# Residual and norm tail: a third residual-row buffer, one shared junk buffer for both squares, and the order of the squares on ScalarE

A Trainium2 kernel in raw Bass, reviewed for correctness before it was run.

## The reference

~~~python
import jax, jax.numpy as jnp
from jax import lax
import numpy as np
D_MODEL = 1024
BATCH = 1
SEQ = 1024
DEPTH = 1
D_FF = 2816
GLA_HEADS = 4
GLA_DK = D_MODEL // 2
GLA_DV = D_MODEL
GLA_HK = GLA_DK // GLA_HEADS
GLA_HV = GLA_DV // GLA_HEADS
GLA_GATE_RANK = 16
GLA_GATE_NORMALIZER = 16.0
GLA_CHUNK = 64
CONV_DIM = D_MODEL
CONV_WIDTH = 31
SPLIT_SIZES = (GLA_DK, GLA_DK, GLA_DV, GLA_GATE_RANK, GLA_DV, 2 * CONV_DIM, 2 * D_MODEL)
SPLIT_POINTS = tuple(int(s) for s in np.cumsum(SPLIT_SIZES)[:-1])
MIX_IN_WIDTH = int(sum(SPLIT_SIZES))
EPS = 1e-6
kernel_name = "hybrid_gla_conformer_conv_macaron"
def rms_norm(x, g):
    x32 = x.astype(jnp.float32)
    y = x32 * lax.rsqrt(jnp.mean(x32 * x32, axis=-1, keepdims=True) + EPS)
    return y.astype(x.dtype) * g
def layer_norm(x, g, b):
    x32 = x.astype(jnp.float32)
    mu = jnp.mean(x32, axis=-1, keepdims=True)
    var = jnp.mean(jnp.square(x32 - mu), axis=-1, keepdims=True)
    return ((x32 - mu) * lax.rsqrt(var + EPS)).astype(x.dtype) * g + b
def swiglu_ffn(h, w_in, w_out):
    gate, up = jnp.split(h @ w_in, 2, axis=-1)
    return (jax.nn.silu(gate) * up) @ w_out
def gla_chunked(q, k, v, log_a):
    B, S, H, HK = q.shape
    HV = v.shape[-1]
    n = S // GLA_CHUNK
    def to_chunks(t):
        return t.reshape(B, n, GLA_CHUNK, H, t.shape[-1]).transpose(1, 0, 3, 2, 4)
    qc, kc, vc = to_chunks(q), to_chunks(k), to_chunks(v)
    bc = jnp.cumsum(to_chunks(log_a), axis=-2)
    causal = jnp.tril(jnp.ones((GLA_CHUNK, GLA_CHUNK), dtype=bool))[:, :, None]
    def step(state, inp):
        q_, k_, v_, b_ = inp
        diff = b_[..., :, None, :] - b_[..., None, :, :]
        decay = jnp.exp(jnp.where(causal, diff, -jnp.inf))
        attn = jnp.einsum('bhik,bhjk,bhijk->bhij', q_, k_, decay)
        o = jnp.einsum('bhij,bhjv->bhiv', attn, v_) + jnp.einsum('bhik,bhkv->bhiv', q_ * jnp.exp(b_), state)
        b_last = b_[..., -1:, :]
        k_dec = k_ * jnp.exp(b_last - b_)
        state = jnp.exp(b_last[..., 0, :])[..., None] * state + jnp.einsum('bhjk,bhjv->bhkv', k_dec, v_)
        return state, o
    state0 = jnp.zeros((B, H, HK, HV), jnp.float32)
    _, o = lax.scan(step, state0, (qc, kc, vc, bc))
    return o.transpose(1, 0, 3, 2, 4).reshape(B, S, H, HV)
def causal_depthwise_conv(u, w, b):
    y = lax.conv_general_dilated(
        u, w[:, None, :].astype(u.dtype), window_strides=(1,), padding=((CONV_WIDTH - 1, 0),),
        dimension_numbers=('NWC', 'WIO', 'NWC'), feature_group_count=u.shape[-1])
    return y + b
def token_mixer(h, w_mix_in, gla_w_gate_up, gla_b_gate, gla_norm_g, gla_w_proj,
                conv_dw_w, conv_dw_b, conv_ln_g, conv_ln_b, conv_w_proj, w_mix_out):
    B, S, _ = h.shape
    z = h @ w_mix_in
    q, k, v, g_lr, og, cu, gates = jnp.split(z, SPLIT_POINTS, axis=-1)
    q = q.reshape(B, S, GLA_HEADS, GLA_HK).astype(jnp.float32) * (GLA_HK ** -0.5)
    k = k.reshape(B, S, GLA_HEADS, GLA_HK).astype(jnp.float32)
    v = v.reshape(B, S, GLA_HEADS, GLA_HV).astype(jnp.float32)
    gate_logit = (g_lr @ gla_w_gate_up + gla_b_gate).astype(jnp.float32)
    log_a = (jax.nn.log_sigmoid(gate_logit) / GLA_GATE_NORMALIZER).reshape(B, S, GLA_HEADS, GLA_HK)
    o = gla_chunked(q, k, v, log_a)
    o = rms_norm(o, gla_norm_g.astype(jnp.float32)).reshape(B, S, GLA_DV).astype(h.dtype)
    y_gla = (o * jax.nn.silu(og)) @ gla_w_proj
    ua, ub = jnp.split(cu, 2, axis=-1)
    u = ua * jax.nn.sigmoid(ub)
    u = causal_depthwise_conv(u, conv_dw_w, conv_dw_b)
    u = jax.nn.silu(layer_norm(u, conv_ln_g, conv_ln_b))
    y_conv = u @ conv_w_proj
    gate_a, gate_b = jnp.split(jax.nn.sigmoid(gates), 2, axis=-1)
    return (gate_a * y_gla + gate_b * y_conv) @ w_mix_out
def setup_inputs(seed: int = 0) -> dict:
    key = jax.random.key(seed)
    ks = jax.random.split(key, 24)
    f32 = jnp.float32
    L = DEPTH
    def nrm(k, shape, scale):
        return jax.random.normal(k, shape, f32) * scale
    def gain(k, shape):
        return 1.0 + 0.05 * jax.random.normal(k, shape, f32)
    return {
        "x": jax.random.normal(ks[0], (BATCH, SEQ, D_MODEL), f32),
        "ffn1_pre_g": gain(ks[1], (L, D_MODEL)),
        "ffn1_w_in": nrm(ks[2], (L, D_MODEL, 2 * D_FF), D_MODEL ** -0.5),
        "ffn1_w_out": nrm(ks[3], (L, D_FF, D_MODEL), D_FF ** -0.5),
        "ffn1_post_g": gain(ks[4], (L, D_MODEL)),
        "mix_pre_g": gain(ks[5], (L, D_MODEL)),
        "w_mix_in": nrm(ks[6], (L, D_MODEL, MIX_IN_WIDTH), D_MODEL ** -0.5),
        "gla_w_gate_up": nrm(ks[7], (L, GLA_GATE_RANK, GLA_DK), GLA_GATE_RANK ** -0.5),
        "gla_b_gate": nrm(ks[8], (L, GLA_DK), 0.1),
        "gla_norm_g": gain(ks[9], (L, GLA_HV)),
        "gla_w_proj": nrm(ks[10], (L, GLA_DV, D_MODEL), GLA_DV ** -0.5),
        "conv_dw_w": nrm(ks[11], (L, CONV_WIDTH, CONV_DIM), CONV_WIDTH ** -0.5),
        "conv_dw_b": nrm(ks[12], (L, CONV_DIM), 0.02),
        "conv_ln_g": gain(ks[13], (L, CONV_DIM)),
        "conv_ln_b": nrm(ks[14], (L, CONV_DIM), 0.02),
        "conv_w_proj": nrm(ks[15], (L, CONV_DIM, D_MODEL), CONV_DIM ** -0.5),
        "w_mix_out": nrm(ks[16], (L, D_MODEL, D_MODEL), D_MODEL ** -0.5),
        "mix_post_g": gain(ks[17], (L, D_MODEL)),
        "ffn2_pre_g": gain(ks[18], (L, D_MODEL)),
        "ffn2_w_in": nrm(ks[19], (L, D_MODEL, 2 * D_FF), D_MODEL ** -0.5),
        "ffn2_w_out": nrm(ks[20], (L, D_FF, D_MODEL), D_FF ** -0.5),
        "ffn2_post_g": gain(ks[21], (L, D_MODEL)),
    }
def reference(x, ffn1_pre_g, ffn1_w_in, ffn1_w_out, ffn1_post_g,
              mix_pre_g, w_mix_in, gla_w_gate_up, gla_b_gate, gla_norm_g, gla_w_proj,
              conv_dw_w, conv_dw_b, conv_ln_g, conv_ln_b, conv_w_proj, w_mix_out, mix_post_g,
              ffn2_pre_g, ffn2_w_in, ffn2_w_out, ffn2_post_g):
    for l in range(DEPTH):
        f = swiglu_ffn(rms_norm(x, ffn1_pre_g[l]), ffn1_w_in[l], ffn1_w_out[l])
        x = x + 0.5 * rms_norm(f, ffn1_post_g[l])
        m = token_mixer(rms_norm(x, mix_pre_g[l]), w_mix_in[l], gla_w_gate_up[l], gla_b_gate[l],
                        gla_norm_g[l], gla_w_proj[l], conv_dw_w[l], conv_dw_b[l], conv_ln_g[l],
                        conv_ln_b[l], conv_w_proj[l], w_mix_out[l])
        x = x + rms_norm(m, mix_post_g[l])
        f = swiglu_ffn(rms_norm(x, ffn2_pre_g[l]), ffn2_w_in[l], ffn2_w_out[l])
        x = x + 0.5 * rms_norm(f, ffn2_post_g[l])
    return x
_drawn_inputs = setup_inputs
def setup_inputs(seed=0):
    import zlib
    import numpy as np
    out = dict(_drawn_inputs(seed))
    spreads = {}
    factors = {'conv_dw_b': 2.878, 'conv_ln_b': 5.617, 'ffn2_post_g': 3.473}
    for name, (base, spread) in spreads.items():
        noise = np.random.default_rng([zlib.crc32(name.encode()), seed]).standard_normal(out[name].shape)
        drawn = base * np.exp(spread * noise) if base else spread * noise
        out[name] = __import__('jax').numpy.asarray(drawn.astype(out[name].dtype))
    for name, factor in factors.items():
        out[name] = (out[name] * factor).astype(out[name].dtype)
    return out
~~~

## The kernel before

This version passed the check below.

Parts that the change does not touch are left out, as marked.

~~~python
import concourse.bass as bass
from concourse import mybir
from contextlib import ExitStack
D, SEQ, DFF = 1024, 1024, 2816
HEADS, DK, DV, RANK = 4, 128, 256, 16
TAPS = 31
EPS = 1e-6
P = 128
KT = D // P
TT = SEQ // P
HALF = SEQ // 2
FPAIRS = DFF // P // 2
C_Q, C_K, C_V = 0, HEADS * DK, 2 * HEADS * DK
C_LR = C_V + HEADS * DV
C_OG = C_LR + RANK
C_UA = C_OG + D
C_UB = C_UA + D
C_GA = C_UB + D
C_GB = C_GA + D
V_FFN1, V_MIX, V_FFN2, V_CB, V_LG, V_LB, V_BG, V_GN = 0, 8, 16, 24, 32, 40, 48, 52
VROWS = 54
S_FFN1 = 0
S_LR = S_FFN1 + 2 * FPAIRS
S_HEAD = S_LR + 1
S_GP = S_HEAD + 8 * HEADS
S_CP = S_GP + 4
S_FFN2 = S_CP + 4
S_END = S_FFN2 + 2 * FPAIRS
U_IN0 = 0
U_FFN1 = U_IN0 + 4
U_X = U_FFN1 + 4 * FPAIRS
U_N1B = U_X + 2
U_LR2 = U_N1B + 4
U_HEAD = U_LR2
U_GP = U_HEAD + 16 * HEADS
U_CP = U_GP + 8
# ... lines 37 to 40 left out
G_HEAD = G_FFN1 + 4 + 16 * FPAIRS + 4
G_LN = G_HEAD + 16 * HEADS
G_CP = G_LN + 4
G_FFN2 = G_CP + 16 * 4
H_LG, H_KT, H_LV, H_DIAG, H_ST, H_O, H_OT = 0, 1, 2, 9, 10, 12, 14
# ... lines 46 to 49 left out
O_END = O_FFN2 + 2 * FPAIRS
CPLACE = [0, 1, 2, 5, 6, 7, 3, 4]
GP_KS = [6, 7, 0, 1, 2, 3, 4, 5]
CT_KS = [7, 3, 0, 1, 2, 4, 5, 6]
POOL_TILES = (1, 3, 5)
# ... lines 55 to 59 left out
def build(nc, x, ffn1_pre_g, ffn1_w_in, ffn1_w_out, ffn1_post_g, mix_pre_g, w_mix_in, gla_w_gate_up,
# ... lines 61 to 63 left out
    ACT, ALU = mybir.ActivationFunctionType, mybir.AluOpType
# ... lines 65 to 73 left out
    def scratch(name, shape):
        return nc.dram_tensor(name, shape, F32, kind="Internal").ap()
# ... lines 76 to 81 left out
    with ctx:
        BASE = -(-nc.sbuf_base // 32) * 32
        def at(name, kb, shape, dt=F32):
            return nc.alloc_sbuf_tensor_at(name, shape, dt, offset=BASE + int(kb * 1024))
        XH = at("XH", 0, [P, KT, SEQ], FR)
        XL = at("XL", 32, [P, KT, SEQ], FR)
        w_raw = at("w_raw", 64, [P, 2, KT, 256])
        w_h = at("w_h", 80, [P, 2, KT, 256], FR)
        w_l = at("w_l", 96, [P, 2, KT, 256], FR)
        FACC = at("FACC", 112, [P, TT * D])
        H = at("H", 144, [P, 2, 2, SEQ], FR)
        vec_rows = at("vec_rows", 184, [P, P])
        cw_rows = at("cw_rows", 185, [P, 2, P])
        mask_rows = at("mask_rows", 186, [P, 8, P])
        o_raw = at("o_raw", 160, [P, 2, D])
        o_h = at("o_h", 168, [P, 2, D], FR)
        o_l = at("o_l", 176, [P, 2, D], FR)
        xt = at("xt", 184, [P, 2, D])
        junk_s = [at("junk_s1", 196, [P, D]), at("junk_s2", 200, [P, D])]
        junk_w = [at("junk_w1", 160, [P, D]), at("junk_w2", 164, [P, D])]
        gB = at("gB", 192, [P, D])
        sgt = at("sgt", 196, [P, 2, 512])
        hf = at("hf", 200.25, [P, 2, 512])
        glrT = at("glrT", 112, [RANK, SEQ])
        b_sb = at("b_sb", 116, [P, SEQ])
        q_sb = at("q_sb", 120, [P, SEQ])
        k_sb = at("k_sb", 124, [P, SEQ])
        R = at("R", 128, [P, 3, SEQ])
        ON = at("ON", 128, [P, TT, DV])
        qb = at("qb", 140, [P, SEQ])
        kdT = at("kdT", 144, [P, SEQ])
        v_sb = at("v_sb", 148, [P, TT, DV])
        og = at("og", 156, [P, 2, SEQ])
        S_sb = at("S_sb", 164, [P, TT, DV])
        A_sb = at("A_sb", 172, [P, TT, P])
# ... lines 117 to 121 left out
        CB = at("CB", 144, [P, KT, SEQ])
        OTF = at("OTF", 112, [P, KT - 2, SEQ])
# ... lines 124 to 136 left out
        PU = nc.alloc_psum_tensor("PU", [P, 2, 2, 512], F32)
        PG = nc.alloc_psum_tensor("PG", [P, 2, 1024], F32)
        def sem(name):
            return ctx.enter_context(nc.semaphore(name))
        raw_full = [sem("raw_full0"), sem("raw_full1")]
        w_hi, w_lo = sem("w_hi"), sem("w_lo")
        o_full = [sem("o_full0"), sem("o_full1")]
        o_hi, o_lo = sem("o_hi"), sem("o_lo")
        unit_done = sem("unit_done")
        unit_free = [sem("unit_free0"), sem("unit_free1")]
        g_done = sem("g_done")
        g_free = [sem("g_free0"), sem("g_free1")]
        sg_ready, h_hi, h_lo = sem("sg_ready"), sem("h_hi"), sem("h_lo")
        ident_in, mask_in, const_set, rows_in, rows_zero, cols_ps, cols_ready = [sem(n) for n in (
            "ident_in", "mask_in", "const_set", "rows_in", "rows_zero", "cols_ps", "cols_ready")]
        x_in = [sem(f"x_in{t}") for t in range(TT)]
        x_full = [sem("x_full0"), sem("x_full1")]
        gb_full, sq1, rs1, post_a, x_new = [sem(n) for n in ("gb_full", "sq1", "rs1", "post_a", "x_new")]
        pre_mul, gain_in = sem("pre_mul"), sem("gain_in")
        x_stored = [sem(f"x_stored{t}") for t in range(TT)]
        sq2, rs2, xn_ready, xt_hi, pow_in = [sem(n) for n in ("sq2", "rs2", "xn_ready", "xt_hi", "pow_in")]
        wgu_full, lg_act, la_done, b_done, d_ready, e_ready, t_ready = [sem(n) for n in (
            "wgu_full", "lg_act", "la_done", "b_done", "d_ready", "e_ready", "t_ready")]
        qb_exp, qb_ready, el_ready, state_step, gla_zero = [sem(n) for n in (
            "qb_exp", "qb_ready", "el_ready", "state_step", "gla_zero")]
        o_sq, o_rs, pool_mul, conv_step, conv_free, ot_stored = [sem(n) for n in (
            "o_sq", "o_rs", "pool_mul", "conv_step", "conv_free", "ot_stored")]
        gate_stored = [sem("gate_stored0"), sem("gate_stored1")]
        c_stored = [sem("c_stored0"), sem("c_stored1")]
        ot_full, ot_lo, ct_lo, c_early, c_late, c_sum = [sem(n) for n in (
            "ot_full", "ot_lo", "ct_lo", "c_early", "c_late", "c_sum")]
        m_ready, centred, sq_ready, sq_sum, rs_ready, diag_ready, scaled, c_act, mm_t = [sem(n) for n in (
# ... lines 169 to 175 left out
        def _(sp):
            def raw(s, par, parts):
# ... lines 178 to 182 left out
                for dst, src in parts:
                    sp.dma_start(dst, src).then_inc(raw_full[par], 16)
            def two_blocks(s, par, va, ca, vb, cb):
                raw(s, par, [(w_raw[:, par, :, 0:P], va[:, :, ds(ca, P)]),
                             (w_raw[:, par, :, P:2 * P], vb[:, :, ds(cb, P)])])
            def one_block(s, par, va, ca):
                raw(s, par, [(w_raw[:, par, 0:4, 0:P], va[:, 0:4, ds(ca, P)]),
                             (w_raw[:, par, 4:8, 0:P], va[:, 4:8, ds(ca, P)])])
            def wide(s, par, va, ca):
                raw(s, par, [(w_raw[:, par, 0:4, :], va[:, 0:4, ds(ca, 2 * P)]),
                             (w_raw[:, par, 4:8, :], va[:, 4:8, ds(ca, 2 * P)])])
            def oraw(o, r, v, row):
                if not (isinstance(o, int) and o < 2):
                    sp.wait_ge(o_lo, o - 1)
                sp.dma_start(o_raw[:, r:r + 1, :], v[:, ds(row, 1), :]).then_inc(o_full[r], 16)
            def norm(q0, src, dst, done):
                for a in range(2):
                    sp.dma_start(xt[:, a, :], src[:, a, :]).then_inc(x_full[a], 16)
                for t in range(TT):
                    sp.wait_ge(x_new, q0 + t + 1)
                    sp.dma_start(dst[:, t, :], FACC[:, t * D:(t + 1) * D]).then_inc(done[t], 16)
                    if t + 2 < TT:
                        sp.dma_start(xt[:, t % 2, :], src[:, t + 2, :]).then_inc(x_full[t % 2], 16)
            def load_x(tiles):
                for t in tiles:
                    sp.dma_start(FACC[:, t * D:(t + 1) * D], xv[:, t, :]).then_inc(x_in[t], 16)
            def load_rows(row, vec, n, done):
                sp.dma_start(vec_rows[row:row + n, :], vec[0, :].rearrange("(r c) -> r c", c=P)).then_inc(done, 16)
            load_x(range(1))
            sp.dma_start(ident[:, :], ident_c).then_inc(ident_in, 16)
            load_x(range(1, 3))
            sp.wait_ge(rows_zero, 2)
            load_rows(V_FFN1, ffn1_pre_g, 8, gain_in)
            load_x(range(3, 4))
            two_blocks(S_FFN1, 0, w1v, 0, w1v, DFF)
            for row, vec, n in ((V_MIX, mix_pre_g, 8), (V_FFN2, ffn2_pre_g, 8),
                                (V_CB, conv_dw_b, 8), (V_LG, conv_ln_g, 8), (V_LB, conv_ln_b, 8),
                                (V_BG, gla_b_gate, 4), (V_GN, gla_norm_g, 2)):
# ... lines 221 to 225 left out
            load_x(range(4, TT))
            sp.dma_start(mask_rows[:, :, :], masks_c).then_inc(mask_in, 16)
            def ffn(s0, o0, wv, ov):
                with sp.Fori(1, FPAIRS) as i:
                    for a in range(2):
                        two_blocks(s0 + 2 * i + a, (s0 + a) % 2, wv, (2 * i + a) * P, wv, DFF + (2 * i + a) * P)
                    for a in range(2):
                        oraw(o0 + 2 * i + a, a, ov, 2 * i + a)
            for a in range(2):
                oraw(O_FFN1 + a, a, o1v, a)
            ffn(S_FFN1, O_FFN1, w1v, o1v)
            one_block(S_LR, S_LR % 2, wmv, C_LR)
            one_block(S_HEAD, S_HEAD % 2, wmv, C_OG)
            sp.dma_start(gB[:, :], ffn1_post_g[0, :].partition_broadcast(P)).then_inc(gb_full, 16)
            sp.wait_ge(cols_ready, 4)
            norm(0, xv, x1_d, x_stored)
            def head(h, first):
                s = S_HEAD + 8 * h
                par = [(S_HEAD + j) % 2 for j in range(8)]
                if not first:
                    one_block(s + J_OG0, par[J_OG0], wmv, C_OG + h * DV)
                one_block(s + J_OG1, par[J_OG1], wmv, C_OG + h * DV + P)
                if first:
                    two_blocks(s + J_QK, par[J_QK], wmv, C_Q + h * DK, wmv, C_K + h * DK)
                if first:
                    sp.wait_ge(unit_done, U_LR2)
                else:
                    sp.wait_ge(g_done, G_HEAD + 16 * h - 15)
                sp.dma_start(wgu[:, :], gla_w_gate_up[0, :, ds(h * DK, DK)]).then_inc(wgu_full, 16)
                if not first:
                    two_blocks(s + J_QK, par[J_QK], wmv, C_Q + h * DK, wmv, C_K + h * DK)
# ... lines 257 to 328 left out
                    if i:
                        wide(s, s % 2, wcv, (i + 1) * 2 * P)
                    for a in range(2):
                        oraw(O_CP + 2 * (i + 1) + a, a, omv, 2 * (i + 1) + a)
            for a in range(2):
                two_blocks(S_FFN2 + a, (S_FFN2 + a) % 2, w2v, a * P, w2v, DFF + a * P)
            for a in range(2):
                oraw(O_FFN2 + a, a, o2v, a)
            sp.wait_ge(h_lo, HU_FFN2)
            sp.dma_start(gB[:, :], mix_post_g[0, :].partition_broadcast(P)).then_inc(gb_full, 16)
            norm(8, x1_d, x2_d, x_stored)
            sp.dma_start(gB[:, :], ffn2_post_g[0, :].partition_broadcast(P)).then_inc(gb_full, 16)
            ffn(S_FFN2, O_FFN2, w2v, o2v)
            for t in range(TT):
                sp.wait_ge(x_stored[t], 32)
            norm(16, x2_d, outv, [out_stored] * TT)
            sp.wait_ge(out_stored, 16 * TT)
        @block.tensor
        def _(pe):
            def dense(dst, hi, lo, xh, xl, ks=range(KT), ready=None):
                for n, k in enumerate(ks):
                    if ready and n in ready:
                        pe.wait_ge(*ready[n])
                    pe.matmul(dst, hi(k), xh(k), start=(n == 0), stop=False)
                    pe.matmul(dst, hi(k), xl(k), start=False, stop=False)
                    last = pe.matmul(dst, lo(k), xh(k), start=False, stop=(n == KT - 1))
                return last
            def unit(u, p, s, par, half, nblk, ready=None, ks=range(KT), between=None):
                pe.wait_ge(w_lo, s + 1)
                pe.wait_ge(unit_free[p], u)
                tok = slice(half * HALF, (half + 1) * HALF)
# ... lines 360 to 377 left out
            def out_half(half, n0, o, wait_a, wait_b, fresh, tps=(0, 1)):
                for tp in tps:
                    for a in range(2):
                        if tp == 0:
                            pe.wait_ge(h_lo, (wait_a, wait_b)[a])
                            pe.wait_ge(o_lo, o + a + 1)
                        for t in (0, 1):
                            tok = slice((4 * half + 2 * tp + t) * P, (4 * half + 2 * tp + t + 1) * P)
                            for n in range(2):
                                if a == 0:
                                    g_wait(t, n0 + 2 * tp - (1 if n == 0 and not (fresh and tp == 0) else 0))
                                dst = PG[:, t, n * 512:(n + 1) * 512]
                                col = slice(n * 512, (n + 1) * 512)
# ... lines 391 to 393 left out
                                if a == 1:
                                    last.then_inc(g_done, 1)
            def transposes(banks, free, done, n, p0, half, fps):
                if fps[0] == 0:
                    pe.wait_ge(xn_ready, p0 + 4 * half + 4)
                for fp in fps:
                    pe.wait_ge(free[fp % 2], n // 2 + fp // 2)
                    for fi in range(2):
                        f = 2 * fp + fi
                        for j in range(4):
                            c = (4 * half + j) * D + f * P
                            last = pe.transpose(banks(fp % 2, fi)[:, j * P:(j + 1) * P], FACC[:, c:c + P], ident[:, :])
                    last.then_inc(done, 1)
            def u_transposes(u, p0, half, fps=range(4)):
                transposes(lambda p, b: PU[:, p, b, :], unit_free, unit_done, u, p0, half, fps)
            def g_transposes(g, p0, half, fps):
                transposes(lambda p, b: PG[:, p, b * 512:(b + 1) * 512], g_free, g_done, g, p0, half, fps)
            def filled(free, n):
                return {2 * fp: (free[fp % 2], n // 2 + fp // 2 + 1) for fp in range(4)}
            def ffn(s0, u0, g0, hu0, o0, p0, next_first):
                def parts(i, first=False):
                    s, hu, o, g = s0 + 2 * i, hu0 + 4 * i, o0 + 2 * i, g0 // 2 + 2 + 8 * i
                    def ab(idx, ready=None, between=None):
                        unit(u0 // 2 + 2 * i + idx // 2, idx % 2, s + idx % 2, (s0 + idx) % 2, idx // 2, 2, ready,
                             between=between)
# ... lines 419 to 422 left out
                    return ab, out0, out1
                def rest(ab, out0, out1, ready=None):
                    ab(2, ready)
                    out0((0,))
# ... lines 427 to 551 left out
            with pe.Fori(1, HEADS) as h:
                head(h, False)
            def gp(e, half, between=None):
                ready = {n: (ot_lo, KT * half + n + 1) for n in range(KT)} if e == 0 else None
                unit(U_GP // 2 + e, half, S_GP + e, (S_GP + e) % 2, half, 2, ready, GP_KS, between)
# ... lines 557 to 595 left out
        def _(act):
            A = act.activation
            def hi(par, full, used, nblk=2):
                act.wait_ge(raw_full[par], full)
                if used is not None:
                    act.wait_ge(unit_done, used)
                A(w_h[:, par, :, 0:nblk * P], w_raw[:, par, :, 0:nblk * P], ACT.Copy).then_inc(w_hi, 1)
            def full(s, turns):
                return 32 * (s // 2 + 1) + 32 * turns
            def ohi(i, a, o0, g):
                act.wait_ge(o_full[a], 16 * (o0 // 2 + 1) + 16 * i)
                if not (isinstance(g, int) and g == 0):
                    act.wait_ge(g_done, g)
                A(o_h[:, a, :], o_raw[:, a, :], ACT.Copy).then_inc(o_hi, 1)
            def facc(t):
                return FACC[:, t * D:(t + 1) * D]
            def square1(t, q0, g, junk):
                act.wait_ge(g_free[t % 2], g + 2 * (t % 4 // 2) + 2)
                if q0 + t:
                    act.wait_ge(sq1, q0 + t)
                if t >= 4:
                    act.wait_ge(rs1, q0 + t - 3)
                A(junk[0][:, :], facc(t), ACT.Square, accum_out=st[:, t % 4:t % 4 + 1]).then_inc(sq1, 1)
            def square2(t, p0, junk):
                if p0:
                    act.wait_ge(x_new, p0 - 8 + t + 1)
                else:
                    act.wait_ge(x_in[t], 16)
                if p0 + t:
                    act.wait_ge(sq2, p0 + t)
                A(junk[1][:, :], facc(t), ACT.Square, accum_out=st[:, 12 + t % 4:13 + t % 4]).then_inc(sq2, 1)
            def scale(t, p0):
                act.wait_ge(x_stored[t], 2 * p0)
                act.wait_ge(rs2, p0 + t + 1)
                A(facc(t), facc(t), ACT.Copy, scale=st[:, 20 + t % 4:21 + t % 4]).then_inc(xn_ready, 1)
            def fill(banks, done, n, gain, half):
                for fp in range(4):
                    act.wait_ge(done, n + fp + 1)
                    for fi in range(2):
                        f = 2 * fp + fi
                        A(XH[:, f, half * HALF:(half + 1) * HALF], banks(fp % 2, fi), ACT.Copy,
                          scale=cols[:, gain + f:gain + f + 1]).then_inc(xt_hi, 1)
            def u_fill(u, gain, half):
                fill(lambda p, b: PU[:, p, b, :], unit_done, u, gain, half)
            def g_fill(g, gain, half):
                fill(lambda p, b: PG[:, p, b * 512:(b + 1) * 512], g_done, g, gain, half)
# ... lines 642 to 648 left out
            def ffn(s0, u0, g0, o0, gain, last_turn):
                def ahead(i, a, nblk=2):
                    s = s0 + 2 + a
                    hi(s % 2, full(s, i), u0 + 4 * i + 3 + a, nblk)
                def step(i, after_a0=None):
                    evacuate(i, 0, u0)
                    for r in range(2):
# ... lines 656 to 665 left out
                    step(i)
                i = FPAIRS - 1
                evacuate(i, 0, u0)
                for r in range(2):
                    ohi(i, r, o0, g0 + 4 + 16 * i)
                evacuate(i, 1, u0)
                last_turn(i, lambda a, nblk: ahead(i, a, nblk), g0 // 2 + 2 + 8 * i)
            for t in range(4):
                square2(t, 0, junk_s)
            act.wait_ge(cols_ready, 1)
            hi(0, 32, None)
            u_fill(U_IN0, V_FFN1, 0)
            for t in range(4, 8):
                square2(t, 0, junk_s)
            hi(1, 32, None)
            def ffn1_last(i, ahead, g):
                def s1(t):
                    square1(t, 0, g + 6 * (t // 4), junk_w)
                def s2(t):
                    square2(t, 8, junk_w)
                s1(0), s1(1), s2(0), s1(2), s2(1), s1(3), s2(2), scale(0, 8), scale(1, 8), s2(3), scale(2, 8), scale(3, 8)
                evacuate(i, 2, U_FFN1)
                ahead(0, 1)
                g_fill(G_N1A, V_MIX, 0)
                evacuate(i, 3, U_FFN1)
                ahead(1, 1)
                s1(4), s1(5), s2(4), s1(6), s2(5), scale(4, 8), s1(7), s2(6), scale(5, 8), scale(6, 8), s2(7)
            ffn(S_FFN1, U_FFN1, G_FFN1, O_FFN1, V_FFN1, ffn1_last)
            def to_gate(h, k, half):
                j = J_G0 + k
                act.wait_ge(unit_done, U_HEAD + 16 * h + 2 * j + half + 1)
                if k == 0:
                    act.wait_ge(pool_mul, 8 * h + 7 + half)
                else:
                    act.wait_ge(gate_stored[half], 32 * h + 16)
                A(tmp[:, half, :, :], PU[:, half, :, :], ACT.Sigmoid).then_inc(unit_free[half], 1)
                act.wait_ge(unit_free[half], U_HEAD // 2 + 8 * h + j + 1)
                act.dma_start(gate_d[:, ds(2 * h + k, 1), :, half * HALF:(half + 1) * HALF]
                              .rearrange("a f p t -> p (a f) t"), tmp[:, half, :, :]).then_inc(gate_stored[half], 16)
            def head(h, first):
                u0 = U_HEAD + 16 * h
                g0 = G_HEAD + 16 * h
# ... lines 708 to 721 left out
                def exps(first, last):
                    for m in range(first, last):
                        act.wait_ge(d_ready, 8 * h + m + 1)
                        A(R[:, m % 3, :], R[:, m % 3, :], ACT.Exp, scale=1.0 / 16).then_inc(e_ready, 1)
                if first:
                    to_tmp(J_OG0, 0, 0, 0)
# ... lines 728 to 736 left out
                if first:
                    to_tmp(J_OG0, 1, 1, 0)
                    ahead(J_OG1)
                A(st[:, 28:29], cols[:, ds(V_BG + h, 1)], ACT.Copy).then_inc(lg_act, 1)
                act.wait_ge(lg_act, 4 * h + 1)
                act.wait_ge(g_done, g0 + H_LG + 1)
                A(R[:, 0, :], PG[:, 0, :], ACT.Abs, bias=st[:, 28:29]).then_inc(lg_act, 1)
                act.wait_ge(lg_act, 4 * h + 2)
                A(R[:, 0, :], R[:, 0, :], ACT.Exp, scale=-1.0).then_inc(lg_act, 1)
                act.wait_ge(lg_act, 4 * h + 3)
                A(R[:, 0, :], R[:, 0, :], ACT.Ln, bias=1.0).then_inc(lg_act, 1)
# ... lines 748 to 759 left out
                exps(0, 3)
                A(qb[:, :], b_sb[:, :], ACT.Exp, scale=1.0 / 16).then_inc(qb_exp, 1)
                A(el[:, :], b_sb[:, P - 1:SEQ:P], ACT.Exp, scale=1.0 / 16).then_inc(el_ready, 1)
                ahead(J_V)
                for half in range(2):
# ... lines 765 to 777 left out
                for half in range(2):
                    act.wait_ge(g_done, g0 + H_O + half + 1)
                    for c in range(4):
                        act.wait_ge(o_sq, 8 * h + 4 * half + c)
                        A(junk_o[:, :], PG[:, half, c * DV:(c + 1) * DV], ACT.Square,
                          accum_out=st[:, 4 * half + c:4 * half + c + 1]).then_inc(o_sq, 1)
                    act.wait_ge(o_rs, 2 * h + half + 1)
                    for c in range(4):
# ... lines 786 to 796 left out
            for half in range(2):
                act.wait_ge(unit_done, U_GP - 1 + half)
                for k in GP_KS:
# ... lines 800 to 802 left out
                    else:
                        act.wait_ge(ot_full, 16 * (KT - 2))
                        src = OTF[:, k, half * HALF:(half + 1) * HALF]
                    A(XH[:, k, half * HALF:(half + 1) * HALF], src, ACT.Copy).then_inc(xt_hi, 1)
                if half == 0:
                    to_gate(HEADS - 1, 1, 1)
# ... lines 809 to 828 left out
            for k in range(KT):
# ... lines 830 to 834 left out
                if k == 0:
                    A(vr[:, :, :].rearrange("p a n -> p (a n)"), CB[:, CPLACE[0], :], ACT.Square).then_inc(sq_ready, 1)
                    continue
                if k >= 3:
                    act.wait_ge(sq_sum, k - 2)
                A(sq[:, k % 2, :], CB[:, CPLACE[k], :], ACT.Square).then_inc(sq_ready, 1)
            for half in range(2):
                store_m(2, half)
# ... lines 843 to 868 left out
            hi((S_FFN2 + 1) % 2, full(S_FFN2 + 1, 0), U_CP + 8)
            def s1(t):
                square1(t, 8, G_CP // 2 + 24 + 4 * (t // 4), junk_s)
            def s2(t):
                square2(t, 16, junk_s)
            def sc(t):
# ... lines 875 to 879 left out
            def ffn2_last(i, ahead, g):
                for t in range(4):
                    square1(t, 16, g + 4 * (t // 4), junk_w)
                evacuate(i, 2, U_FFN2)
                evacuate(i, 3, U_FFN2)
                for t in range(4, 8):
                    square1(t, 16, g + 4 * (t // 4), junk_w)
            ffn(S_FFN2, U_FFN2, G_FFN2, O_FFN2, V_FFN2, ffn2_last)
        @block.vector
        def _(dve):
            TT_, STT, TS = dve.tensor_tensor, dve.scalar_tensor_tensor, dve.tensor_scalar
            posts = [0]
            def post(t, q0):
                f = FACC[:, t * D:(t + 1) * D]
                dve.wait_ge(rs1, q0 + t + 1)
                dve.wait_ge(x_full[t % 2], 16 * (q0 // 2 + t // 2 + 1))
                r = st[:, 4 + t % 4:5 + t % 4]
                if t in POOL_TILES:
                    dve.wait_ge(pre_mul, len(POOL_TILES) * q0 // 8 + POOL_TILES.index(t) + 1)
                    STT(f, f, r, xt[:, t % 2, :], ALU.mult, ALU.add).then_inc(x_new, 1)
                    return
                dve.wait_ge(gb_full, 2 * q0 + 16)
                posts[0] += 1
                STT(f, f, r, gB[:, :], ALU.mult, ALU.mult).then_inc(post_a, 1)
                dve.wait_ge(post_a, posts[0])
                TT_(f, f, xt[:, t % 2, :], ALU.add).then_inc(x_new, 1)
            def fill(banks, free, gain, half, hi0):
                for fp in range(4):
                    for fi in range(2):
                        f = 2 * fp + fi
                        dve.wait_ge(xt_hi, hi0 + 8 * half + f + 1)
                        last = STT(XL[:, f, half * HALF:(half + 1) * HALF], banks(fp % 2, fi),
                                   cols[:, gain + f:gain + f + 1], XH[:, f, half * HALF:(half + 1) * HALF],
                                   ALU.mult, ALU.subtract)
                    last.then_inc(free[fp % 2], 1)
            def u_fill(gain, half, hi0):
                fill(lambda p, b: PU[:, p, b, :], unit_free, gain, half, hi0)
            def g_fill(gain, half, hi0):
                fill(lambda p, b: PG[:, p, b * 512:(b + 1) * 512], g_free, gain, half, hi0)
            def add_out(t, g, first=False):
                for n in range(2):
# ... lines 921 to 925 left out
            def hidden(i, idx, u0, hu0):
                p, a, half = idx % 2, idx % 2, idx // 2
                sg0 = hu0 - 8 * (hu0 > HU_CP)
                dve.wait_ge(sg_ready, sg0 + 4 * i + idx + 1)
                TT_(hf[:, p, :], PU[:, p, 1, :], sgt[:, p, :], ALU.mult).then_inc(unit_free[p], 1)
                dve.wait_ge(h_hi, hu0 + 4 * i + idx + 1)
                tok = slice(half * HALF, (half + 1) * HALF)
                TT_(H[:, a, 1, tok], hf[:, p, :], H[:, a, 0, tok], ALU.subtract).then_inc(h_lo, 1)
            def ffn(u0, g0, hu0, gain, hi0, last_turn):
                def rest(i, g):
# ... lines 936 to 952 left out
                last_turn(i, g0 + 4 + 16 * i)
            def scale(t):
                f = FACC[:, t * D:(t + 1) * D]
                dve.wait_ge(rs2, t + 1)
                TS(f, f, st[:, 20 + t % 4:21 + t % 4], None, ALU.mult).then_inc(xn_ready, 1)
            scale(0)
            dve.wait_ge(cols_ps, 1)
# ... lines 960 to 962 left out
            dve.wait_ge(w_hi, 1)
            TT_(w_l[:, 0, :, :], w_raw[:, 0, :, :], w_h[:, 0, :, :], ALU.subtract).then_inc(w_lo, 1)
            dve.wait_ge(cols_ready, 1)
            u_fill(V_FFN1, 0, 0)
# ... lines 967 to 973 left out
            def ffn1_last(i, g):
                def ps(t):
                    post(t, 0)
                def add(t):
                    add_out(t, g + 4 * (t // 4))
                add(0), add(1), ps(0), add(2), ps(1), add(3), ps(2), ps(3)
# ... lines 980 to 992 left out
            with dve.Fori(0, HEADS) as h:
# ... lines 994 to 996 left out
                def minus(m):
# ... lines 998 to 1006 left out
                    TT_(rv[:, :, 1, :], bv[:, :, 1, :], mid, ALU.subtract)
                    TT_(rv[:, :, 0, :], mid, bv[:, :, 0, :], ALU.subtract).then_inc(d_ready, 1)
                def times(m):
                    dve.wait_ge(e_ready, 8 * h + m + 1)
                    r = R[:, m % 3, :]
                    if m == 0:
                        TT_(r, r, k_sb[:, :], ALU.mult).then_inc(t_ready, 1)
                        return
                    n = 1 << (m - 1)
                    rv, qv, kv = [y.rearrange("p (c s n) -> p c s n", s=2, n=n) for y in (r, q_sb[:, :], k_sb[:, :])]
                    TT_(rv[:, :, 1, :], rv[:, :, 1, :], qv[:, :, 1, :], ALU.mult)
                    TT_(rv[:, :, 0, :], rv[:, :, 0, :], kv[:, :, 0, :], ALU.mult).then_inc(t_ready, 1)
                def select(lv):
                    dve.wait_ge(gla_zero, 2)
# ... lines 1021 to 1035 left out
                dve.wait_ge(lg_act, 4 * h + 2)
                TS(R[:, 1, :], PG[:, 0, :], cols[:, ds(V_BG + h, 1)], 0.0, ALU.add, ALU.min).then_inc(g_free[0], 1)
                dve.wait_ge(g_free[0], gf + 1)
                dve.wait_ge(lg_act, 4 * h + 4)
                TT_(R[:, 1, :], R[:, 1, :], R[:, 0, :], ALU.subtract).then_inc(la_done, 1)
                dve.wait_ge(la_done, h + 1)
                for c in range(TT):
# ... lines 1043 to 1053 left out
                dve.wait_ge(qb_exp, h + 1)
                TT_(qb[:, :], qb[:, :], q_sb[:, :], ALU.mult).then_inc(qb_ready, 1)
                dve.wait_ge(g_done, g0 + H_KT + 1)
                minus(3)
# ... lines 1058 to 1089 left out
                def conv(a):
# ... lines 1091 to 1093 left out
                    for w in range(TAPS):
                        for half in range(2):
# ... lines 1096 to 1101 left out
                            else:
                                dve.wait_ge(conv_step, per * (2 * h + a) + n - 1)
                                op = STT(o, src, tap, o, ALU.mult, ALU.add)
                            op.then_inc(conv_step if n < per else conv_free, 1)
                conv(0)
                for d in range(2):
# ... lines 1108 to 1112 left out
            def gated(e, half):
                dve.wait_ge(gt_full[half], 16 * (e + 1))
                if e == 0:
                    m = mt[:, half, :, :]
                    dve.wait_ge(unit_free[half], U_GP // 2 + 1)
                    TT_(m, m, gt[:, half, :, :], ALU.mult).then_inc(m_ready, 1)
                    return
                dve.wait_ge(unit_done, U_GP + 2 * e + half + 1)
                dve.wait_ge(m_stored[half], 16 * e)
                TT_(mt[:, half, :, :], PU[:, half, :, :], gt[:, half, :, :], ALU.mult).then_inc(unit_free[half], 1)
            vrf = vr[:, :, :].rearrange("p a n -> p (a n)")
            def c_tile(k):
# ... lines 1125 to 1127 left out
            for k in (KT - 2, KT - 1):
                dve.wait_ge(c_late, 32)
                dve.wait_ge(c_sum, k - 1)
                TT_(vrf, vrf, c_tile(k), ALU.add).then_inc(c_sum, 1)
            gated(1, 0)
            gated(1, 1)
            def square_sum(k):
                dve.wait_ge(sq_ready, k + 1)
                if k > 1:
                    dve.wait_ge(sq_sum, k - 1)
                TT_(vrf, vrf, sq[:, k % 2, :], ALU.add).then_inc(sq_sum, 1)
            dve.wait_ge(g_done, G_LN + 2)
            for k in range(KT):
                if k < KT - 1:
                    v = c_tile(k).rearrange("p (a n) -> p a n", a=2)
                    TT_(v, v, PG[:, :, 0:512], ALU.subtract).then_inc(centred, 1)
                else:
                    for half in range(2):
                        v = CB[:, CPLACE[k], half * HALF:(half + 1) * HALF]
                        TT_(v, v, PG[:, half, 0:512], ALU.subtract).then_inc(g_free[half], 1)
                if k >= 2:
                    square_sum(k - 1)
            square_sum(KT - 1)
            gated(2, 0)
            dve.wait_ge(g_done, G_LN + 3)
            TS(st[:, 0:TT], PG[:, 0, 0:TT], EPS, None, ALU.add).then_inc(g_free[0], 1)
            gated(2, 1)
            dve.wait_ge(rs_ready, 1)
# ... lines 1156 to 1160 left out
            for k in range(KT):
                TT_(c_tile(k), c_tile(k), PG[:, 1, :], ALU.mult).then_inc(scaled if k < KT - 1 else g_free[1], 1)
            gated(3, 0)
            for half in range(2):
                for n, k in enumerate(CT_KS):
                    tok = slice(half * HALF, (half + 1) * HALF)
                    dve.wait_ge(xt_hi, 48 + 8 * half + n + 1)
                    TT_(XL[:, k, tok], CB[:, CPLACE[k], tok], XH[:, k, tok], ALU.subtract).then_inc(ct_lo, 1)
                if half == 0:
                    gated(3, 1)
            def post2(t):
                post(t, 8)
            for i in range(4):
                for half in range(2):
                    n = 2 * i + half
                    dve.wait_ge(unit_done, U_CP + n + 1)
                    dve.wait_ge(gt_full[half], 64 + 16 * (i + 1))
                    TT_(gt[:, half, :, :], PU[:, half, :, :], gt[:, half, :, :], ALU.mult).then_inc(unit_free[half], 1)
                    dve.wait_ge(unit_free[half], U_CP // 2 + i + 1)
                    dve.wait_ge(mt_full[half], 16 * (i + 1))
                    TT_(hf[:, :, :], gt[:, half, :, :], mt[:, half, :, :], ALU.add).then_inc(mm_t, 1)
                    dve.wait_ge(h_hi, HU_CP + n + 1)
                    if half:
# ... lines 1184 to 1203 left out
        def _(pool):
            PT, PS = pool.tensor_tensor, pool.tensor_scalar
# ... lines 1206 to 1322 left out
INPUTS = ["x", "ffn1_pre_g", "ffn1_w_in", "ffn1_w_out", "ffn1_post_g", "mix_pre_g", "w_mix_in", "gla_w_gate_up",
          "gla_b_gate", "gla_norm_g", "gla_w_proj", "conv_dw_w", "conv_dw_b", "conv_ln_g", "conv_ln_b",
          "conv_w_proj", "w_mix_out", "mix_post_g", "ffn2_pre_g", "ffn2_w_in", "ffn2_w_out", "ffn2_post_g"]
def kernel(**inputs):
# ... lines 1327 to 1336 left out
    args = [nc.dram_tensor(n, a.shape, mybir.dt.from_np(a.dtype), kind="ExternalInput").ap() for n, a in arrays.items()]
    out = nc.dram_tensor("out_dram", (1, SEQ, D), mybir.dt.float32, kind="ExternalOutput").ap()
# ... lines 1339 to 1342 left out
~~~

## The change

The residual rows that `post` adds back were double-buffered in `xt`, so each load had to wait for the tile two places earlier. The change adds a third buffer with its own `x_full` semaphore and lets the loads run three tiles ahead. Space comes from sharing one junk output between `square1` and `square2`. The third buffer takes the freed half of `o_raw` at the two FFN ends and the idle `hf` area after the conv projection. It also issues the last `square1` of the first FFN ahead of a `scale` that waits for a store.

~~~diff
--- before.py
+++ after.py
@@ -96,10 +96,10 @@
         o_raw = at("o_raw", 160, [P, 2, D])
         o_h = at("o_h", 168, [P, 2, D], FR)
         o_l = at("o_l", 176, [P, 2, D], FR)
         xt = at("xt", 184, [P, 2, D])
-        junk_s = [at("junk_s1", 196, [P, D]), at("junk_s2", 200, [P, D])]
-        junk_w = [at("junk_w1", 160, [P, D]), at("junk_w2", 164, [P, D])]
+        junk_s, xt_s = at("junk_s", 196, [P, D]), at("xt_s", 200.25, [P, D])
+        junk_w, xt_w = at("junk_w", 160, [P, D]), at("xt_w", 164, [P, D])
         gB = at("gB", 192, [P, D])
         sgt = at("sgt", 196, [P, 2, 512])
         hf = at("hf", 200.25, [P, 2, 512])
         glrT = at("glrT", 112, [RANK, SEQ])
@@ -149,9 +149,9 @@
         sg_ready, h_hi, h_lo = sem("sg_ready"), sem("h_hi"), sem("h_lo")
         ident_in, mask_in, const_set, rows_in, rows_zero, cols_ps, cols_ready = [sem(n) for n in (
             "ident_in", "mask_in", "const_set", "rows_in", "rows_zero", "cols_ps", "cols_ready")]
         x_in = [sem(f"x_in{t}") for t in range(TT)]
-        x_full = [sem("x_full0"), sem("x_full1")]
+        x_full = [sem(f"x_full{b}") for b in range(3)]
         gb_full, sq1, rs1, post_a, x_new = [sem(n) for n in ("gb_full", "sq1", "rs1", "post_a", "x_new")]
         pre_mul, gain_in = sem("pre_mul"), sem("gain_in")
         x_stored = [sem(f"x_stored{t}") for t in range(TT)]
         sq2, rs2, xn_ready, xt_hi, pow_in = [sem(n) for n in ("sq2", "rs2", "xn_ready", "xt_hi", "pow_in")]
@@ -194,16 +194,23 @@
             def oraw(o, r, v, row):
                 if not (isinstance(o, int) and o < 2):
                     sp.wait_ge(o_lo, o - 1)
                 sp.dma_start(o_raw[:, r:r + 1, :], v[:, ds(row, 1), :]).then_inc(o_full[r], 16)
-            def norm(q0, src, dst, done):
-                for a in range(2):
-                    sp.dma_start(xt[:, a, :], src[:, a, :]).then_inc(x_full[a], 16)
+            def norm(q0, src, dst, done, o_last=None):
+                third = xt_s if q0 == 8 else xt_w
+                def load(t):
+                    buf = third[:, :] if t % 3 == 2 else xt[:, t % 3, :]
+                    sp.dma_start(buf, src[:, t, :]).then_inc(x_full[t % 3], 16)
+                load(0)
+                load(1)
+                if o_last:
+                    sp.wait_ge(o_lo, o_last)
+                load(2)
                 for t in range(TT):
                     sp.wait_ge(x_new, q0 + t + 1)
                     sp.dma_start(dst[:, t, :], FACC[:, t * D:(t + 1) * D]).then_inc(done[t], 16)
-                    if t + 2 < TT:
-                        sp.dma_start(xt[:, t % 2, :], src[:, t + 2, :]).then_inc(x_full[t % 2], 16)
+                    if t + 3 < TT:
+                        load(t + 3)
             def load_x(tiles):
                 for t in tiles:
                     sp.dma_start(FACC[:, t * D:(t + 1) * D], xv[:, t, :]).then_inc(x_in[t], 16)
             def load_rows(row, vec, n, done):
@@ -237,9 +244,9 @@
             one_block(S_LR, S_LR % 2, wmv, C_LR)
             one_block(S_HEAD, S_HEAD % 2, wmv, C_OG)
             sp.dma_start(gB[:, :], ffn1_post_g[0, :].partition_broadcast(P)).then_inc(gb_full, 16)
             sp.wait_ge(cols_ready, 4)
-            norm(0, xv, x1_d, x_stored)
+            norm(0, xv, x1_d, x_stored, O_CP)
             def head(h, first):
                 s = S_HEAD + 8 * h
                 par = [(S_HEAD + j) % 2 for j in range(8)]
                 if not first:
@@ -340,9 +347,9 @@
             sp.dma_start(gB[:, :], ffn2_post_g[0, :].partition_broadcast(P)).then_inc(gb_full, 16)
             ffn(S_FFN2, O_FFN2, w2v, o2v)
             for t in range(TT):
                 sp.wait_ge(x_stored[t], 32)
-            norm(16, x2_d, outv, [out_stored] * TT)
+            norm(16, x2_d, outv, [out_stored] * TT, O_END)
             sp.wait_ge(out_stored, 16 * TT)
         @block.tensor
         def _(pe):
             def dense(dst, hi, lo, xh, xl, ks=range(KT), ready=None):
@@ -608,23 +615,27 @@
                     act.wait_ge(g_done, g)
                 A(o_h[:, a, :], o_raw[:, a, :], ACT.Copy).then_inc(o_hi, 1)
             def facc(t):
                 return FACC[:, t * D:(t + 1) * D]
+            squares = [0, 0]
+            def square(t, kind, junk):
+                for n, done in zip(squares, (sq1, sq2)):
+                    if n:
+                        act.wait_ge(done, n)
+                squares[kind] += 1
+                A(junk[:, :], facc(t), ACT.Square, accum_out=st[:, 12 * kind + t % 4:12 * kind + t % 4 + 1])\
+                    .then_inc((sq1, sq2)[kind], 1)
             def square1(t, q0, g, junk):
                 act.wait_ge(g_free[t % 2], g + 2 * (t % 4 // 2) + 2)
-                if q0 + t:
-                    act.wait_ge(sq1, q0 + t)
                 if t >= 4:
                     act.wait_ge(rs1, q0 + t - 3)
-                A(junk[0][:, :], facc(t), ACT.Square, accum_out=st[:, t % 4:t % 4 + 1]).then_inc(sq1, 1)
+                square(t, 0, junk)
             def square2(t, p0, junk):
                 if p0:
                     act.wait_ge(x_new, p0 - 8 + t + 1)
                 else:
                     act.wait_ge(x_in[t], 16)
-                if p0 + t:
-                    act.wait_ge(sq2, p0 + t)
-                A(junk[1][:, :], facc(t), ACT.Square, accum_out=st[:, 12 + t % 4:13 + t % 4]).then_inc(sq2, 1)
+                square(t, 1, junk)
             def scale(t, p0):
                 act.wait_ge(x_stored[t], 2 * p0)
                 act.wait_ge(rs2, p0 + t + 1)
                 A(facc(t), facc(t), ACT.Copy, scale=st[:, 20 + t % 4:21 + t % 4]).then_inc(xn_ready, 1)
@@ -677,8 +688,9 @@
             u_fill(U_IN0, V_FFN1, 0)
             for t in range(4, 8):
                 square2(t, 0, junk_s)
             hi(1, 32, None)
+            act.wait_ge(sq2, TT)
             def ffn1_last(i, ahead, g):
                 def s1(t):
                     square1(t, 0, g + 6 * (t // 4), junk_w)
                 def s2(t):
@@ -688,9 +700,9 @@
                 ahead(0, 1)
                 g_fill(G_N1A, V_MIX, 0)
                 evacuate(i, 3, U_FFN1)
                 ahead(1, 1)
-                s1(4), s1(5), s2(4), s1(6), s2(5), scale(4, 8), s1(7), s2(6), scale(5, 8), scale(6, 8), s2(7)
+                s1(4), s1(5), s2(4), s1(6), s2(5), s1(7), scale(4, 8), s2(6), scale(5, 8), scale(6, 8), s2(7)
             ffn(S_FFN1, U_FFN1, G_FFN1, O_FFN1, V_FFN1, ffn1_last)
             def to_gate(h, k, half):
                 j = J_G0 + k
                 act.wait_ge(unit_done, U_HEAD + 16 * h + 2 * j + half + 1)
@@ -891,19 +903,21 @@
             posts = [0]
             def post(t, q0):
                 f = FACC[:, t * D:(t + 1) * D]
                 dve.wait_ge(rs1, q0 + t + 1)
-                dve.wait_ge(x_full[t % 2], 16 * (q0 // 2 + t // 2 + 1))
+                dve.wait_ge(x_full[t % 3], 16 * ((3, 3, 2)[t % 3] * (q0 // 8) + t // 3 + 1))
+                third = xt_s if q0 == 8 else xt_w
+                res = third[:, :] if t % 3 == 2 else xt[:, t % 3, :]
                 r = st[:, 4 + t % 4:5 + t % 4]
                 if t in POOL_TILES:
                     dve.wait_ge(pre_mul, len(POOL_TILES) * q0 // 8 + POOL_TILES.index(t) + 1)
-                    STT(f, f, r, xt[:, t % 2, :], ALU.mult, ALU.add).then_inc(x_new, 1)
+                    STT(f, f, r, res, ALU.mult, ALU.add).then_inc(x_new, 1)
                     return
                 dve.wait_ge(gb_full, 2 * q0 + 16)
                 posts[0] += 1
                 STT(f, f, r, gB[:, :], ALU.mult, ALU.mult).then_inc(post_a, 1)
                 dve.wait_ge(post_a, posts[0])
-                TT_(f, f, xt[:, t % 2, :], ALU.add).then_inc(x_new, 1)
+                TT_(f, f, res, ALU.add).then_inc(x_new, 1)
             def fill(banks, free, gain, half, hi0):
                 for fp in range(4):
                     for fi in range(2):
                         f = 2 * fp + fi
~~~

## The check

The check is the build for the chip, then a run in the instruction-level simulator with its race detector on. The run must end, and the outputs must be finite and agree with the reference within bounds. The ways it can end:

A. it passes
B. a data race: two accesses to the same memory (SBUF, PSUM or DRAM) that nothing orders, a PSUM bank conflict among them
C. a semaphore race: a wait that different increments can meet, or an increment or clear that is not ordered with a wait and can change what the wait sees
D. deadlock or hang: instructions wait on each other for ever, whether the build finds the cycle, the simulator stops, or the run times out
E. NaN or inf turns up in an output or on the way
F. wrong values: finite, but they differ from the reference by more than the check allows
G. a read of memory that was never written or still holds another tile's data, or an access out of bounds
H. the build refuses the kernel: no space, an operand or instruction that the hardware rules do not allow, or a check of the builder such as low-precision accumulation
I. the chip stops the program with an error

## The review, before the run

**`xt_w` (164–168 KB), q0 = 0 and 16.** This is exactly `o_raw[:, 1, :]`. `load(2)` is the first DMA into it and comes after `sp.wait_ge(o_lo, o_last)`. In `oraw`, row `o` waits for `o_lo >= o - 1` before reusing the slot of row `o - 2`, so `o_lo >= n` means rows 0 to n-1 are consumed. FPAIRS is 11, so with `O_FFN1` at 0 `O_CP` is 22. `O_END` covers all rows, so both waits drain `o_raw`. All row loads are issued earlier in SP order, so the wait cannot starve itself.

The next owner of these bytes is `S_sb`. The last `xt_w` reader is `post(5)`. `square2(7)`, which wrote here before the change, comes later than that, so any order that protected the old junk protects the new reads.

**`xt_s` (200.25–204.25 KB), q0 = 8.** It coincides with `hf`. FFN2 rows 0 and 1 are already in `o_raw` at that point, so `xt_w` would be wrong here, and the code avoids it. SP waits `sp.wait_ge(h_lo, HU_FFN2)` before `norm(8)`, so the conv projection's reads of `hf` are done. The next `hf` write is the first FFN2 `hidden`. It needs `sg_ready` from `evacuate`, and ScalarE reaches `evacuate` only after the squares that wait for `x_new` up to 16. `post(5)` is before that.

**`x_full` counts.** Each norm loads tiles 0,3,6 / 1,4,7 / 2,5, which gives 3, 3 and 2 loads. The wait `16 * ((3, 3, 2)[t % 3] * (q0 // 8) + t // 3 + 1)` gives 16, 32, 48 and then 64 onward for slots 0 and 1. Slot 2 gets 16, 32, then 48, 64, then 80, 96. `load(t + 3)` follows `x_new >= q0 + t + 1`, so the slot's reader has finished and its wait has passed. No slot has two DMAs in flight. SP and VectorE choose the same buffer with the same expressions.

**Junk sharing.** `square` waits for all earlier squares of both kinds. `squares` is counted at trace time, and every call is outside a `Fori`, so the counts match the old `q0 + t` and `p0 + t`. The accumulator columns are unchanged: 0–3 and 12–15.

**Junk against the next owner.** `junk_s` now covers `sgt` (196–200 KB) at startup, where the old `square2` wrote at 200 KB. The next ScalarE write to `sgt` is the first `evacuate`, and `act.wait_ge(sq2, TT)` closes that write-after-write.

Before FFN2, `square2(7)` is also the last junk writer, and there is no explicit wait. `scale(7, 16)` waits for `rs2 >= 24`, which follows `sq2 >= 24`. That call is in unseen lines, but `sc` is defined just before `ffn`, and `ffn` takes no hook at its start where the call could sit later. This place deserves the least trust.

At the first FFN's end, `junk_w` (160–164 KB) overlaps `og[:, 1, :]`. The second output-gate block presumably follows the half-1 transposes, which need `scale(7)` and so `square2(7)`. The first block occupies 156–160 KB and does not overlap.

**Startup use of 196–200 KB.** The visible staging is at 184–190 KB. Anything persistent there would already have been overwritten by `sgt`. Only an unseen short-lived constant could conflict.

**Reordering.** `s1(7)` now precedes `scale(4, 8)`. It needs `add_out(7)` and `rs1 >= 4`. The only consumer of half-1 `xn_ready` waits for all four scales, and `scale(5)` already came after `s1(7)`. No cycle appears.

**DRAM.** `norm(8)` reads `x1_d` after `h_lo`, which follows every `x_stored` through `scale`. `norm(16)` still waits for `x_stored[t] >= 32`.

**Build, memory and numerics.** There is one more semaphore, 4 KB buffers within already used ranges, and the same shapes, dtypes and partitions. Every third-buffer read follows its load. The arithmetic is unchanged.

Chances: A 88%, B 7%, C 1%, D 2%, E 0.3%, F 0.7%, G 0.5%, H 0.4%, I 0.1%.
Forecast: A.

## The result

The version passed the check.

## An earlier try

An earlier version of this change failed with a data race:

~~~text
RaceCondition: Single-core race (core 0)
WRITE(sgt_68) without proper synchronization with prior op WRITE(junk_s_63) which is Activation instruction #17, but this WRITE is only synchronized with Activation instructions through #16.
Prior Instruction I-6280 : ACT Activation wait:S[sq2]>=7 out=[dt.float32@junk_s_63_set:[[1024, 128], [1, 1024]], dt.float32@st_98_set+15:[[32, 128], [1, 1]]] in=[dt.float32@FACC_54_set+7168:[[8192, 128], [1, 1024]], 0, 1, 0] func=ActivationFunctionType.Square  update:S[sq2]++1
Current Instruction I-6285 : ACT Activation wait:S[unit_free0]>=2 out=[dt.float32@sgt_68_set:[[1024, 128], [1, 512]]] in=[dt.float32@PU_set:[[2048, 128], [1, 512]], 0, 1, 0] func=ActivationFunctionType.Silu  update:S[sg_ready]++1
~~~

From that version to this one:

~~~diff
--- before.py
+++ after.py
@@ -683,18 +683,19 @@
                 last_turn(i, lambda a, nblk: ahead(i, a, nblk), g0 // 2 + 2 + 8 * i)
             for t in range(4):
                 square2(t, 0, junk_s)
             act.wait_ge(cols_ready, 1)
             hi(0, 32, None)
             u_fill(U_IN0, V_FFN1, 0)
             for t in range(4, 8):
                 square2(t, 0, junk_s)
             hi(1, 32, None)
+            act.wait_ge(sq2, TT)
             def ffn1_last(i, ahead, g):
                 def s1(t):
                     square1(t, 0, g + 6 * (t // 4), junk_w)
                 def s2(t):
                     square2(t, 8, junk_w)
                 s1(0), s1(1), s2(0), s1(2), s2(1), s1(3), s2(2), scale(0, 8), scale(1, 8), s2(3), scale(2, 8), scale(3, 8)
                 evacuate(i, 2, U_FFN1)
                 ahead(0, 1)
                 g_fill(G_N1A, V_MIX, 0)
~~~

## Which parts matter

Each of these was run through the same check:

- the change without its part at lines 612 to 626 (from `def square1(t, q0, g, junk):`) of the kernel before: was refused by the build ("IndexError: too many indices for AP: access pattern is 1-dimensional, but 2 were indexed /   line 1349, in kernel: build(nc, *args, out) /   line 602, in build: @block.scalar")
- the change without its part at lines 895 to 905 (from `dve.wait_ge(x_full[t % 2], 16 * (q0 // 2 + t // 2 + 1))`) of the kernel before: deadlocked ("DeadlockException: Deadlock detected! / simulate(): machine quiescent with 5 timeline(s) still parked — deadlock: /   core 0 I-1821: parked on SemWait { wait: SyncWait { sync_type: semaphore, id: 152, ant_name: Some("xn_ready"), wait_mode: sem_ge_imm, wait_value: Some(16), wait_reg: None }, receive_overhead_ns: 12 }")

## Why

**Shared junk buffer at startup: the tightest place.** `junk_s` sits at 196 KB, the same bytes as `sgt`. In the version before, `square2` wrote the half at 200 KB, outside `sgt`, so no wait was needed between it and the Silu.

The earlier try shows what the move costs. The Silu that writes `sgt` raced with the Square on `FACC+7168` with `st` column 15. That column is 12 + 3, so the Square is `square2(7, 0, junk_s)`. Both instructions run on ScalarE in program order, and the race detector does not accept that as ordering. The report says the Silu was synchronized through #16 and not with #17. Each square waits for the earlier squares, and #17 itself carries `S[sq2]>=7`, so only the last one was open.

The Silu's own wait was `S[unit_free0]>=2`. VectorE's first `u_fill` reaches that with fp 0 and 2 of half 0, so it says nothing about tile 7. The line `act.wait_ge(sq2, TT)` closes the hole, since `sq2` reaches 8 only when tile 7's square is complete. The two versions differ in that line alone, so this pair decides the point.

With the two later sets of `square2`, ScalarE also runs `scale`, whose `act.wait_ge(rs2, p0 + t + 1)` follows the squares. At startup the visible `scale` is VectorE's. This fits the race appearing there and not elsewhere, but `scale(7, 8)`, the `sc` calls before FFN2 and the code that raises `rs2` are left out above.

**Two kinds of square in one buffer.** `square` waits for `sq1` and `sq2` at the counts already issued, where the old code waited only for its own kind. A wait on one kind alone would leave pairs such as `s1(1)` and `s2(0)` writing `junk_w` with no semaphore between them in the printed code, the same class of fault (not run). The run without this part does not test it. There `junk[1][:, :]` in the old `square2` indexes a tensor that is no longer a list, and the build stops with an IndexError.

**`x_full` counts.** Tiles 0,3,6 / 1,4,7 / 2,5 give 3, 3 and 2 loads per norm, and the new wait uses `(3, 3, 2)[t % 3]`. The run with the old `post` deadlocked, and counting shows where. In `norm(0)`, `x_full[0]` reaches 48 with loads 0, 3 and 6. The old wait for `t = 6` is `x_full[0] >= 16 * (0 + 3 + 1) = 64`. The next load on that slot is `load(0)` of `norm(8)`, which stands on SP after the whole `norm(0)` loop. That loop needs `x_new >= 7`, which `post(6)` itself would give.

So `post(6)` on VectorE waits for SP, and SP, earlier in its own code, waits for `post(6)`. The printed waiter, `xn_ready >= 16`, fits TensorE's transposes of half 1 with `p0 = 8`. The printed text does not name the VectorE and SP waiters; they come from the count. The old `post` would also have read `xt[:, 0, :]` for tile 2 after tile 3 had landed there, but the run ended before any comparison.

**`xt_w` over `o_raw[:, 1, :]`.** `sp.wait_ge(o_lo, o_last)` holds `load(2)` until the FFN's rows are split. Without it the DMA could land on a weight row still being read (not run). `square2(7)` waits for `x_new >= 8`, so the next owner of these bytes is safe wherever it was safe against the old junk.

**`xt_s` over `hf`.** `sp.wait_ge(h_lo, HU_FFN2)` precedes `norm(8)`, and `hf` is next written in FFN2. No run removes that wait.

**Not settled.** No run isolates the moved `s1(7)`, and no timing is shown.

## On a chip

The orderings followed above rest on explicit semaphores, and each `x_full` slot has at most one load in flight, which meets the rule in the Trainium skill, page "DMA: Bandwidth & Descriptors", of one semaphore per in-flight slot. Nothing shown measures the chip, so whether the third buffer saves time there stays open, as does agreement of the real activation tables with the simulator.

## The review in hindsight

The forecast was right. The deciding step was to compare the new address of `junk_s` with `sgt` and to ask which semaphore, rather than which program order, separates `square2(7)` from the first `evacuate`: "`act.wait_ge(sq2, TT)` closes that write-after-write." The earlier try raced at exactly that pair when the line was missing.

Its `x_full` count is also borne out: 3, 3 and 2 loads per norm are what the old waits could not meet, and that run deadlocked.

The place it trusted least, the last `square2` before FFN2, held in the passing run. The review could have said why startup differs: the visible startup `scale` is on VectorE, so ScalarE meets no `rs2` wait there. No real flaw otherwise.

## What to carry to other kernels

When a scratch output moves to a new address, list every buffer that overlaps the new bytes and find a semaphore wait or an explicit drain between the last scratch write and the next owner's first write, even when both run on the same engine. A chain in which each write waits for the one before does not by itself cover the last write. When the depth of a buffer ring changes, recount the loads per slot and every wait threshold on the reader's side, because fewer loads per slot can make an old threshold unreachable.
